# A change to a kernel

A Trainium2 kernel in raw Bass. Each change is traced through the code before it is run; then its result is given, and at the end why.

## The inputs

From the reference program:

~~~python
D_MODEL = 1024
BATCH = 1
SEQ = 512
DEPTH = 1
CTX_LEN = 256
GRID_W = 64
N_MIXERS = 3
ALPHA = (2 * DEPTH) ** 0.25
BETA = (8 * DEPTH) ** -0.25
LN_EPS = 1e-6
RMS_EPS = 1e-6
N_MOD = 6
FFN_HIDDEN = -(-8 * D_MODEL // (3 * 256)) * 256
POOL_WINDOWS = (2, 4, 8, 16)
N_POOL_GROUPS = len(POOL_WINDOWS)
POOL_GROUP_DIM = D_MODEL // N_POOL_GROUPS
HGRN_HEAD_DIM = 128
HGRN_HEADS = D_MODEL // HGRN_HEAD_DIM
HGRN_CHUNK = 64
NA_HEAD_DIM = 64
NA_HEADS = D_MODEL // NA_HEAD_DIM
NA_ROWS = 8
NA_COLS = 16
NA_QBLOCK = 16
NA_KBAND = 32
N_POOL_LAYERS = len(range(0, DEPTH, N_MIXERS))
N_HGRN_LAYERS = len(range(1, DEPTH, N_MIXERS))
N_NA_LAYERS = len(range(2, DEPTH, N_MIXERS))
DEPTH_2 = 2
N_MIXERS_2 = 2
N_MLA_LAYERS = (DEPTH_2 + 1) // N_MIXERS_2
N_HYENA_LAYERS = DEPTH_2 // N_MIXERS_2
MLA_HEADS = 8
QK_NOPE_DIM = 128
QK_ROPE_DIM = 64
V_HEAD_DIM = 128
Q_LORA_RANK = 384
KV_LORA_RANK = 256
MLA_IN_DIM = Q_LORA_RANK + KV_LORA_RANK + QK_ROPE_DIM
ROPE_THETA = 10000.0
def setup_inputs(seed=0):
    out = dict(first_inputs(seed))
    for name, value in second_inputs(seed + 1).items():
        if name != "x":
            out[name + "_2"] = value
    return out
def setup_inputs(seed=0):
    import zlib
    import numpy as np
    out = dict(_drawn_inputs(seed))
    spreads = {}
    factors = {'pool_scale': 8.0,
     'mla_g_q_2': 8.0,
     'mla_g_kv_2': 8.0,
     'hy_freq_2': 3.381,
     'ln2_g_2': 2.762,
     'hy_d_bias_2': 2.853,
     'ln2_b_2': 5.025}
    for name, (base, spread) in spreads.items():
        noise = np.random.default_rng([zlib.crc32(name.encode()), seed]).standard_normal(out[name].shape)
        drawn = base * np.exp(spread * noise) if base else spread * noise
        out[name] = __import__('jax').numpy.asarray(drawn.astype(out[name].dtype))
    for name, factor in factors.items():
        out[name] = (out[name] * factor).astype(out[name].dtype)
    return out
~~~

## The kernel

This version passes the check below. Parts that the changes do not touch are left out, as marked.

~~~python
import math
from contextlib import ExitStack, contextmanager
import numpy as np
import concourse.bass as bass
from concourse import mybir
F32 = mybir.dt.float32
F32R = mybir.dt.float32r
I32 = mybir.dt.int32
ACT = mybir.ActivationFunctionType
ALU = mybir.AluOpType
AX_X = mybir.AxisListType.X
P = 128
T = 512
D = 1024
KD = D // P
# ... lines 16 to 18 left out
HEADS, NOPE, ROPE, VD = 8, 128, 64, 128
RQ, RKV = 384, 256
KQ, KKV = RQ // P, RKV // P
# ... lines 22 to 26 left out
EPS_1, EPS_2, EPS_RMS = 1e-6, 1e-5, 1e-6
HY_EMB, HY_W = 33, 64
SM_SCALE = (NOPE + ROPE) ** -0.5
# ... lines 30 to 49 left out
FIRST_CHUNK = {}
_at = 0
for _name, _n in STREAM:
    FIRST_CHUNK[_name] = _at
    _at += _n
N_CHUNKS = _at
class Val:
    def __init__(self, const, step=0):
        self.const, self.step = const, step
    def __add__(self, n):
        return Val(self.const + n, self.step)
    def __mul__(self, n):
        return Val(self.const * n, self.step * n)
    def half(self):
        assert self.step % 2 == 0
        return Val(self.const // 2, self.step // 2)
    def of(self, loop_index):
        return self.const if not self.step else loop_index * self.step + self.const
class Token:
    def __init__(self, count, val):
        self.count, self.val = count, val
    def before(self):
        assert self.val.step
        return Token(self.count, self.val + -self.val.step)
class Count:
    def __init__(self, handle):
        self.handle, self.val = handle, Val(0)
    def did(self, instruction, by=1):
        instruction.then_inc(self.handle, by)
        self.val = self.val + by
        return Token(self, self.val)
class Program:
# ... lines 82 to 84 left out
        self.raw = [self.count("raw_even"), self.count("raw_odd")]
        self.hi_done, self.lo_done = self.count("hi_done"), self.count("lo_done")
        self.used = self.count("chunk_used")
        self.everything = [self.pe, self.act, self.dve, self.pool, *self.raw, self.hi_done, self.lo_done, self.used]
    def count(self, name):
        return Count(self.ctx.enter_context(self.nc.semaphore("s_" + name)))
    def sb(self, ctx, name, shape, dt=F32):
        return ctx.enter_context(self.nc.sbuf_tensor(name, shape, dt))
    def wait(self, engine, *tokens):
        for t in tokens:
            if t is not None:
                engine.wait_ge(t.count.handle, t.val.of(self.index))
# ... lines 97 to 108 left out
def build_program(nc, a, out):
    ctx = ExitStack()
    with ctx:
        p = Program(nc, ctx)
        PE, SC, VE, GP, SP = nc.tensor, nc.scalar, nc.vector, nc.gpsimd, nc.sync
        pe, act, dve, pool, used = p.pe, p.act, p.dve, p.pool, p.used
        wait = p.wait
        X = p.sb(ctx, "x_residual", [P, KD, T])
        AH = p.sb(ctx, "act_hi", [P, KD, T], F32R)
        AL = p.sb(ctx, "act_lo", [P, KD, T], F32R)
# ... lines 119 to 124 left out
        AFF = p.sb(ctx, "affine", [P, 7, 2, KD])
        ident = p.sb(ctx, "identity", [P, P])
        mean_w = p.sb(ctx, "mean_weights", [P, P])
        ones = p.sb(ctx, "ones", [P, P])
        stat = p.sb(ctx, "stat", [P, 4, 4])
        x_sum = p.sb(ctx, "x_sum", [P, T])
        minus_half = p.sb(ctx, "minus_half", [P, 4])
        ps = ctx.enter_context(nc.psum_tensor("ps", [P, 8, 512], F32))
        def par(name, k=0):
            at, n = PARAMS[name]
            assert k < n
            return PV[:, at + k:at + k + 1]
# ... lines 137 to 139 left out
        def f32(ap):
            return ap.bitcast(F32)
        def tile(buf, k):
            if not isinstance(k, Val) or not k.step:
                return buf[:, k.const if isinstance(k, Val) else k, :]
            return buf[:, bass.ds(k.of(p.index), 1), :].rearrange("p a b -> p (a b)")
        def mm3(o, lh, ll, rh, rl, start, stop, **kw):
            PE.matmul(o, lh, rh, start=start, stop=False, **kw)
            PE.matmul(o, lh, rl, start=False, stop=False, **kw)
            return PE.matmul(o, ll, rh, start=False, stop=stop, **kw)
        stream = a["w_stream"]
        def fetch(c):
            if c.step == 0 and c.const >= N_CHUNKS:
                return
            slot = c.const % 2
            if c.const >= 2:
                wait(SP, Token(p.lo_done, c + -1))
            src = stream[c.const] if not c.step else stream[bass.ds(c.of(p.index), 1)].rearrange("a p n -> (a p) n")
            p.raw[slot].did(SP.dma_start(WR[:, slot, :], src), 16)
        def split(c):
            if c.step == 0 and c.const >= N_CHUNKS:
                return
            slot = c.const % 2
            landed = Token(p.raw[slot], c.half() * 16 + 16)
            if c.const >= 2:
                wait(SC, Token(used, c + -1))
            wait(SC, landed)
            p.hi_done.did(SC.activation(WH[:, slot, :], WR[:, slot, :], ACT.Copy))
            wait(GP, Token(p.hi_done, c + 1))
# ... lines 169 to 173 left out
        def take(c):
            if c.step or c.const + 1 not in early:
                split(c + 1)
            fetch(c + 2)
            wait(PE, Token(p.lo_done, c + 1))
            slot = c.const % 2
            return (WH[:, slot, :].rearrange("p (b m) -> p b m", m=P),
                    WL[:, slot, :].rearrange("p (b m) -> p b m", m=P))
        def take_two(c, tiles):
            blocks, done = [take(c), take(c + 1)], []
            behind = 3
            for k in range(KD + behind):
                for bank, at in ((0, k), (1, k - behind)):
                    if 0 <= at < KD:
                        wh, wl = blocks[bank]
                        if bank == 0:
                            wait(PE, tiles[at])
                        ins = mm3(ps[:, bank, :], wh[:, at, :], wl[:, at, :], AH[:, at, :], AL[:, at, :],
                                  at == 0, at == KD - 1)
                        if at == KD - 1:
                            done.append(used.did(ins))
            return done
# ... lines 196 to 205 left out
        with s1:
            MC = 3
            MW = p.sb(s1, "mod_ring", [P, 4, KD, MC * P])
# ... lines 209 to 239 left out
            wait(VE, cleared, Token(mod_used, Val(4)))
            wait(SC, Token(mod_used, Val(4)))
            wait(SC, got_par)
            got_sc = act.did(SC.activation(sc[:, :], par_all("c"), ACT.Silu))
            def reduce_sin(out_ap, arg, turns, np_):
                t = dve.did(VE.tensor_scalar(turns, arg, INV_2PI, ROUND, ALU.mult, ALU.add))
                wait(VE, t)
                t = dve.did(VE.tensor_scalar(turns, turns, ROUND, None, ALU.subtract))
                for part in (PI2_A, PI2_B, PI2_C):
                    wait(VE, t)
                    t = dve.did(VE.scalar_tensor_tensor(out=arg, in0=turns, scalar=-part, in1=arg,
                                                        op0=ALU.mult, op1=ALU.add))
                wait(VE, t)
                t = dve.did(VE.tensor_scalar(arg, arg, PI_LOW, -PI_LOW, ALU.min, ALU.max))
                if out_ap is None:
                    return t
                wait(SC, t)
                return act.did(SC.activation(out_ap, arg, ACT.Sin))
# ... lines 258 to 276 left out
            wait(GP, th)
            tab_done = pool.did(GP.tensor_tensor(tabl[:, :, :], tabr, f32(tabh[:, :, :]), ALU.subtract))
            def modulate(first, ring):
                for slot in range(2):
                    transfer = first + slot
                    wait(SP, Token(mod_used, transfer + 1))
# ... lines 283 to 285 left out
                for k in range(KD):
                    for slot in range(2):
                        src, dst = MW[:, ring + slot, k, :], macc[:, slot, :]
                        if k == 0:
                            wait(VE, Token(s_mod[ring + slot], s_mod[ring + slot].val),
                                 Token(mod_summed, first + (slot + 1)))
                            ins = VE.tensor_scalar(dst, src, sc[:, 0:1], None, ALU.mult)
                        else:
                            wait(VE, t[slot])
                            ins = VE.scalar_tensor_tensor(out=dst, in0=src, scalar=sc[:, k:k + 1], in1=dst,
# ... lines 296 to 300 left out
            def mod_sum(transfer, slot):
                wait(PE, Token(mod_used, transfer + 5))
# ... lines 303 to 310 left out
            wait(SP, fsd_done)
            for k in range(KD):
                got_x = s_x.did(SP.dma_start(X[:, k, :], a["xT"][k * P:(k + 1) * P, :]), 16)
            with p.loop(2, rises, extra=[s_spec, mod_used, mod_summed, *s_mod]) as order:
# ... lines 315 to 317 left out
                for n in range(2):
                    for kind in range(2):
# ... lines 320 to 327 left out
                        wait(GP, got_before)
# ... lines 329 to 337 left out
                        for q in range(4):
                            engine, count = (GP, pool) if q % 2 == 0 else (VE, dve)
# ... lines 340 to 369 left out
            wait(VE, Token(mod_summed, mod_summed.val))
# ... lines 371 to 388 left out
        def layer_norm(tag, arrived, mean_by_sum, eps, to_a, keep, next_chunk):
            st = ExitStack()
            with st:
                sq = p.sb(st, f"{tag}_squares", [P, 4, T])
                var = p.sb(st, f"{tag}_variance", [P, T])
                val = p.sb(st, f"{tag}_values", [P, KD, T])
# ... lines 395 to 406 left out
                summed = [None] * KD
                for k in range(KD):
                    centred = dve.did(VE.tensor_tensor(X[:, k, :], X[:, k, :], ps[:, 0, :], ALU.subtract))
                    wait(SC, centred, summed[k - 4] if k >= 4 else None)
                    squared = act.did(SC.activation(sq[:, k % 4, :], X[:, k, :], ACT.Square))
                    wait(PE, squared)
                    summed[k] = pe.did(PE.matmul(ps[:, 1, :], mean_w[:, :], sq[:, k % 4, :], start=(k == 0),
                                                 stop=(k == KD - 1)))
                wait(VE, summed[-1])
# ... lines 416 to 422 left out
                wait(GP, t)
# ... lines 424 to 430 left out
                gain, bias = to_a if to_a is not None else keep
                ready, scaled = [], []
                def scale(k, columns, dst):
                    return dve.did(VE.scalar_tensor_tensor(out=dst, in0=X[:, k, :], scalar=columns[:, k:k + 1],
                                                           in1=ps[:, 3, :], op0=ALU.mult, op1=ALU.mult))
                if to_a is None:
                    for k in range(KD):
                        wait(SC, scale(k, gain, val[:, k, :]))
                        ready.append(act.did(SC.activation(X[:, k, :], val[:, k, :], ACT.Identity,
                                                           bias=bias[:, k:k + 1])))
                    return ready
                his = []
                for k in range(KD + 1):
                    if k < KD:
                        scaled.append(scale(k, gain, val[:, k, :]))
                        wait(SC, scaled[k])
                        his.append(act.did(SC.activation(AH[:, k, :], val[:, k, :], ACT.Identity,
                                                         bias=bias[:, k:k + 1])))
# ... lines 449 to 453 left out
                for k in range(KD):
                    if isinstance(keep[0], float):
                        wait(SC, scaled[k])
                        act.did(SC.activation(X[:, k, :], val[:, k, :], ACT.Identity, scale=keep[0],
                                              bias=keep[1][:, k:k + 1]))
                    else:
                        wait(SC, scale(k, keep[0], X[:, k, :]))
                        act.did(SC.activation(X[:, k, :], X[:, k, :], ACT.Identity, bias=keep[1][:, k:k + 1]))
                return ready
        def settle(*engines):
            for engine in engines:
                wait(engine, *(Token(c, c.val) for c in (pe, act, dve, pool)))
# ... lines 466 to 474 left out
        def split_act(dst_hi, dst_lo, src, ready, hi_by=None):
            wait(VE, ready)
            hi = dve.did(VE.tensor_copy(dst_hi, src))
            wait(VE, hi)
            return dve.did(VE.tensor_tensor(dst_lo, src, f32(dst_hi), ALU.subtract))
# ... lines 480 to 485 left out
        def ffn(tag, up, down, conv, a_ready, gate_col):
            st = ExitStack()
            with st:
# ... lines 489 to 495 left out
                def multiply(c, bank, free):
                    wh, wl = take(c)
                    wait(PE, *free)
# ... lines 499 to 502 left out
                def finish_first(j, u, done, free):
                    if conv is None:
                        wait(SC, done, free)
                        return act.did(SC.activation(CG[:, u, :], ps[:, 2 * u, :], ACT.Silu))
                    return conv3(CA[:, u, :], 2 * u, [column(conv, j * 3 + s) for s in range(3)], done, free)
                def finish_second(j, u, first, done):
                    if conv is None:
                        wait(VE, first, done)
# ... lines 511 to 550 left out
                def down_chunk(c, k, first, last_):
                    wh, wl = take(c)
# ... lines 553 to 575 left out
        def out_linear(layer, rh, rl, tiles):
            base = FIRST_CHUNK[layer]
            def one(c, m, s, first):
                wh, wl = take(c)
                out_bank = tile(ps, m)
                for k in range(KD):
                    if first:
                        wait(PE, tiles[k])
                    ins = mm3(out_bank, wh[:, k, :], wl[:, k, :], rh[:, k, :], rl[:, k, :], k == 0, k == KD - 1)
                done = used.did(ins)
                wait(VE, done)
# ... lines 587 to 597 left out
        wait(SP, tab_done)
# ... lines 599 to 602 left out
        with s2:
# ... lines 604 to 609 left out
            for engine in (VE, SC, GP):
                wait(engine, Token(mod_summed, mod_summed.val))
# ... lines 612 to 615 left out
            wait(GP, got_x, got_decay, stage1_dve, clear)
# ... lines 617 to 619 left out
            def window_sum(engine, count, bufs, k, w, t):
                steps = w.bit_length() - 1
                src, lo, hi, width, at = hx[:, k, :], 1, 0, 2, steps % 2
                low_edge, high_edge = 1, L
                while True:
                    dst = bufs[at % 2]
                    wait(engine, t)
                    t = count.did(engine.tensor_tensor(dst[:, low_edge:high_edge],
                                                       src[:, low_edge - lo:high_edge - lo],
                                                       src[:, low_edge + hi:high_edge + hi], ALU.add))
                    if width == w:
                        return dst, t
                    src, lo, hi = dst, width // 2, width // 2
                    low_edge, high_edge = low_edge + lo, high_edge - hi
                    width, at = 2 * width, at + 1
            inputs = {}
            for k in (0, 1, 4, 2, 3, 5, 6, 7):
                t = dve.did(VE.tensor_scalar(hx[:, k, PAD:PAD + T], X[:, k, :], AFF[:, 0, 0, k:k + 1],
                                             MOD[:, k:k + 1], ALU.mult, ALU.add))
                inputs[k] = t
                wait(SC, t)
                scaled[k] = act.did(SC.activation(X[:, k, :], X[:, k, :], ACT.Copy, scale=ALPHA_1))
            def finish_pool(k, total, t, sub_engine, sub_count):
                w = POOL_WINDOWS[k // 2]
                wait(VE, t)
                inside = dve.did(VE.scalar_tensor_tensor(out=df[:, k, :], in0=total[:, PAD:PAD + T], scalar=1.0 / w,
                                                         in1=hx[:, k, PAD:PAD + T], op0=ALU.mult,
                                                         op1=ALU.subtract))
                sides = ((slice(0, PAD), slice(PAD, 2 * PAD)), (slice(T - PAD, T), slice(T, T + PAD)))
                for side, (cols, at) in enumerate(sides):
                    u = dve.did(VE.tensor_tensor(edge[:, 2 * (k // 4) + side, :], total[:, at],
                                                 icnt[:, k // 2, side * PAD:(side + 1) * PAD], ALU.mult))
                for side, (cols, at) in enumerate(sides):
                    wait(VE, u, inside)
                    t = dve.did(VE.tensor_tensor(df[:, k, cols], edge[:, 2 * (k // 4) + side, :], hx[:, k, at],
                                                 ALU.subtract))
                wait(SC, t)
                hi = act.did(SC.activation(AH[:, k, :], df[:, k, :], ACT.Copy))
                wait(sub_engine, hi)
                lows[k] = sub_count.did(sub_engine.tensor_tensor(AL[:, k, :], df[:, k, :], f32(AH[:, k, :]),
                                                                 ALU.subtract))
            narrow = {}
            for k in range(4):
                wait(GP, narrow[k - 1][1] if k else None)
                narrow[k] = window_sum(GP, pool, (scratch_n[:, 0, :], sums_n[:, k, :]), k, POOL_WINDOWS[k // 2],
                                       inputs[k])
            for k in range(4):
                wait(VE, Token(dve, dve.val))
                total, t = window_sum(VE, dve, (scratch_w[:, 0, :], scratch_w[:, 1, :]), 4 + k,
                                      POOL_WINDOWS[2 + k // 2], inputs[4 + k])
                finish_pool(k, *narrow[k], GP, pool)
                finish_pool(4 + k, total, t, VE, dve)
            arrived = []
            for cc in range(2):
                wh, wl = take(Val(cc))
                for g2 in range(2):
                    g = 2 * cc + g2
                    wait(PE, lows[2 * g], lows[2 * g + 1])
                    for m in range(2):
                        for k in range(2):
                            b = (g2 * 2 + m) * 2 + k
                            ins = mm3(ps[:, 2 * g + m, :], wh[:, b, :], wl[:, b, :], AH[:, 2 * g + k, :],
                                      AL[:, 2 * g + k, :], k == 0, k == 1)
                done = used.did(ins)
                wait(VE, done)
                for m in range(4 * cc, 4 * cc + 4):
                    wait(VE, scaled[m])
                    arrived.append(dve.did(VE.scalar_tensor_tensor(out=X[:, m, :], in0=ps[:, m, :],
                                                                   scalar=AFF[:, 0, 1, m:m + 1], in1=X[:, m, :],
                                                                   op0=ALU.mult, op1=ALU.add)))
        ready = layer_norm("n0", arrived, False, EPS_1, (AFF[:, 1, 0, :], AFF[:, 1, 1, :]),
                           (AFF[:, 2, 0, :], AFF[:, 2, 1, :]), FIRST_CHUNK["up_1"])
        for engine in (VE, SC):
            wait(engine, Token(s_spec, s_spec.val))
        arrived = ffn("f0", "up_1", "down_1", None, ready, G2)
        ready = layer_norm("n1", arrived, False, EPS_1, (par_all("ln_g1"), par_all("ln_b1")),
# ... lines 696 to 810 stand in the diff
                    for i, m in enumerate(tiles_of):
                        for k in range(KQ):
                            b = i * KQ + k
                            ins = mm3(ps[:, m, :], wh[:, b, :], wl[:, b, :], AH[:, k, :], AL[:, k, :],
                                      k == 0, k == KQ - 1)
# ... lines 816 to 921 stand in the diff
            heads_done = Token(dve, dve.val)
            arrived = out_linear("mla_out", OH, OL, [heads_done] * KD)
        ready = layer_norm("n2", arrived, True, EPS_2, (par_all("a_g0"), par_all("a_b0")),
                           (ALPHA_2, AFF[:, 4, 1, :]), FIRST_CHUNK["up_2"])
        arrived = ffn("f1", "up_2", "down_2", "conv0", ready, None)
        ready = layer_norm("n3", arrived, False, EPS_2, (par_all("f_g0"), par_all("f_b0")),
                           (ALPHA_2, AFF[:, 5, 1, :]), FIRST_CHUNK["hy_in"])
        s5 = ExitStack()
        with s5:
            U = p.sb(s5, "hy_branches", [P, 24, T])
            YH = p.sb(s5, "hy_product_hi", [P, 2, 4, T], F32R)
            YL = p.sb(s5, "hy_product_lo", [P, 2, 4, T], F32R)
            FH = p.sb(s5, "dft_fwd_hi", [P, 16, P], F32R)
            FL = p.sb(s5, "dft_fwd_lo", [P, 16, P], F32R)
            IH = p.sb(s5, "dft_inv_hi", [P, 8, HALF], F32R)
            IL = p.sb(s5, "dft_inv_lo", [P, 8, HALF], F32R)
            KS = p.sb(s5, "hy_filter", [P, 4, T])
            s_tab, s_xs, s_ks = p.count("tables"), p.count("x_spill"), p.count("filter_load")
            spilled = []
            SP_wait = ready
            kept_all = Token(act, act.val)
            wait(SP, kept_all)
            for k in range(KD):
                spilled = s_xs.did(SP.dma_start(a["x_spill"][k], X[:, k, :]), 16)
            base = FIRST_CHUNK["hy_in"]
            settle(VE, SC, SP)
            def short_conv(m, bank, done):
                return conv3(tile(U, m), bank, [column("hy_short", m * 3 + s) for s in range(3)], done, None)
            def branch(c, m, bank, read):
                wh, wl = take(c)
                wait(PE, read)
                for k in range(KD):
                    ins = mm3(ps[:, bank, :], wh[:, k, :], wl[:, k, :], AH[:, k, :], AL[:, k, :],
                              k == 0, k == KD - 1)
                return short_conv(m, bank, used.did(ins))
            b0, b1 = (short_conv(Val(u), u, done) for u, done in enumerate(take_two(Val(base), ready)))
            with p.loop(11, per(2, act=2, dve=4)):
                for u, b in ((0, b0), (1, b1)):
                    branch(Val(base + 2 + u, 2), Val(2 + u, 2), u, Token(dve, Val(b.val.const, 4)))
            branches = Token(dve, dve.val)
            raw_t = X[:, 0:4, :].rearrange("p a b -> p (a b)")
            raw_i = X[:, 4:8, :].rearrange("p a b -> p (a b)")
            wait(SP, spilled)
            s_tab.did(SP.dma_start(raw_t, a["dft_fwd"].rearrange("p a b -> p (a b)")), 16)
            got_tabs = s_tab.did(SP.dma_start(raw_i, a["dft_inv"].rearrange("p a b -> p (a b)")), 16)
            wait(VE, got_tabs)
            flat = lambda t: t[:, :, :].rearrange("p a b -> p (a b)")
            for raw_, h_, l_ in ((raw_t, FH, FL), (raw_i, IH, IL)):
                tabs_done = split_act(flat(h_), flat(l_), raw_, None)
            def conv_half(order, n, z_ready):
                wait(PE, z_ready)
                zsplit = []
                for q in range(4):
                    for m in range(4):
                        zt_ = U[:, 4 * n + m, :].rearrange("p (t two) -> p two t", two=2)
                        src = zt_[:, q // 2, (q % 2) * P:(q % 2 + 1) * P]
                        ins = PE.transpose(ps[:, q, m * P:(m + 1) * P], src, ident[:, :])
                    t = pe.did(ins)
                    wait(SC, t)
                    hi = act.did(SC.activation(AH[:, 4 + q, :], ps[:, q, :], ACT.Copy))
                    wait(VE, hi)
                    zsplit.append(dve.did(VE.tensor_tensor(AL[:, 4 + q, :], ps[:, q, :], f32(AH[:, 4 + q, :]),
                                                           ALU.subtract)))
                wait(PE, zsplit[-1])
                mult_done = zsplit[-1]
                for f in range(2):
                    wait(SP, mult_done, tabs_done, Token(s_spec, Val(s_spec.val.const)))
                    ks = s_ks.did(SP.dma_start(KS[:, :, :], a["spectra"][order, n, f]), 16)
# ... lines 990 to 997 left out
                    S = lambda i: X[:, i, :]
# ... lines 999 to 1006 left out
                    wait(GP, zpm, ks)
                    pool.did(GP.tensor_tensor(S(6), S(2), KS[:, 1, :], ALU.mult))
                    t = pool.did(GP.tensor_tensor(S(7), S(3), KS[:, 3, :], ALU.mult))
                    wait(GP, t)
# ... lines 1011 to 1013 left out
                    wait(GP, t)
# ... lines 1015 to 1025 left out
                    sums = []
# ... lines 1027 to 1029 left out
                    for i, dst in enumerate((1, 3, 5, 7)):
                        wait(SC, sums[i])
                        hi = act.did(SC.activation(YH[:, f, i, :], S(dst), ACT.Copy))
                        wait(VE, hi)
# ... lines 1034 to 1037 left out
                for m in range(4):
                    for parity in range(2):
                        n_k = 0
                        for f in range(2):
                            for kind in range(2):
                                b = (kind * 2 + parity) * 2 + f
                                cols = slice(m * P, (m + 1) * P)
# ... lines 1045 to 1068 left out
            wait(SP, r1[-1])
# ... lines 1070 to 1073 left out
        ready = layer_norm("n4", arrived, True, EPS_2, (par_all("a_g1"), par_all("a_b1")),
                           (ALPHA_2, AFF[:, 6, 1, :]), FIRST_CHUNK["up_3"])
        arrived = ffn("f2", "up_3", "down_3", "conv1", ready, None)
        done = layer_norm("n5", arrived, False, EPS_2, None, (par_all("f_g1"), par_all("f_b1")), None)
        s_out = p.count("stored")
        for k in range(KD):
            wait(SP, done[k])
            stored = s_out.did(SP.dma_start(out[k * P:(k + 1) * P, :], X[:, k, :]), 16)
        wait(SP, stored)
        wait(SP, Token(s_xs, s_xs.val))
def time_order():
    return np.concatenate([np.arange(0, T, 2), np.arange(1, T, 2)])
def shape_constants():
# ... lines 1087 to 1114 left out
    rope = np.stack([np.tile(inv_freq, 4), np.tile(np.repeat([-1.0, 1.0], ROPE // 2), 2)], 1).astype(f32)
    swap = np.zeros((P, P), f32)
    rows = np.arange(P)
# ... lines 1118 to 1129 left out
def weight_stream(i):
# ... lines 1131 to 1140 left out
    for g in range(N_GROUPS):
        hs = slice(4 * g, 4 * g + 4)
        nope = uq[:, :, hs, :NOPE].reshape(KQ, P, 2, 2, P).transpose(2, 1, 3, 0, 4).reshape(2, P, 2 * KQ * P)
        rope = uq[:, :, hs, NOPE:].reshape(KQ, P, 2, P).transpose(2, 1, 0, 3).reshape(2, P, KQ * P)
# ... lines 1145 to 1164 left out
def lay_out(i):
    cols = {
# ... lines 1167 to 1170 left out
        "g_kv": columns(i["mla_g_kv_2"][0]), "hy_short": taps(i["hy_w_short_2"][0]),
# ... lines 1172 to 1205 left out
~~~

## The check

Each version is built for the chip and then run in the instruction-level simulator with its race detector on. The run must end, and the outputs must be finite and agree with the reference within bounds. A version can fail by a data race, a semaphore race, a deadlock, NaN or inf, wrong values, a read of memory that it has not written, or a refusal by the build. The simulator fills memory that was never written with NaN and refuses most reads of bytes that still belong to an earlier tile.

## Change 1, to the kernel above

~~~diff
--- before.py
+++ after.py
@@ -696,115 +696,142 @@
                            (ALPHA_2, AFF[:, 3, 1, :]), FIRST_CHUNK["mla_in"])
         s4 = ExitStack()
         with s4:
-            OH = p.sb(s4, "heads_hi", [P, HEADS, T], F32R)
-            OL = p.sb(s4, "heads_lo", [P, HEADS, T], F32R)
             cosv = p.sb(s4, "rope_cos", [P, T])
             sinv = p.sb(s4, "rope_sin", [P, T])
             swap = p.sb(s4, "rope_swap", [P, P])
             rc = p.sb(s4, "rope_consts", [P, 2])
             krh = p.sb(s4, "k_rope_hi", [P, T], F32R)
             krl = p.sb(s4, "k_rope_lo", [P, T], F32R)
-            W0 = p.sb(s4, "rope_a", [P, T])
-            W1 = p.sb(s4, "rope_b", [P, T])
-            s_rope = p.count("rope")
-            settle(SP, VE, SC)
-            s_rope.did(SP.dma_start(swap[:, :], a["rope_swap"]), 16)
-            s_rope.did(SP.dma_start(rc[:, :], a["rope_consts"]), 16)
-            s4a = ExitStack()
-            with s4a:
-                LAT = p.sb(s4a, "latents", [P, 6, T])
-                posi = p.sb(s4a, "positions", [P, T], I32)
-                turns = p.sb(s4a, "rope_turns", [P, T])
-                sq2 = p.sb(s4a, "rms_squares", [P, 2, T])
-                got_rope = s_rope.did(SP.dma_start(posi[:, :], a["positions"].broadcast_to([P, T])), 16)
-                wait(VE, got_rope)
-                t = dve.did(VE.tensor_copy(W0[:, :], posi[:, :]))
-                wait(VE, t)
-                t = dve.did(VE.tensor_scalar(W0[:, :], W0[:, :], rc[:, 0:1], None, ALU.mult))
-                wait(VE, t)
-                t = reduce_sin(None, W0[:, :], turns[:, :], P)
-                wait(SC, t)
-                sine = act.did(SC.activation(sinv[:, :], W0[:, :], ACT.Sin))
-                wait(VE, t)
-                t = dve.did(VE.scalar_tensor_tensor(out=turns[:, :], in0=W0[:, :], scalar=-1.0, in1=W0[:, :],
-                                                    op0=ALU.mult, op1=ALU.max))
-                wait(VE, t)
-                t = dve.did(VE.tensor_scalar(turns[:, :], turns[:, :], -1.0, math.pi / 2, ALU.mult, ALU.add))
-                wait(SC, t)
-                cosine = act.did(SC.activation(cosv[:, :], turns[:, :], ACT.Sin))
-                wait(VE, sine)
-                signed = dve.did(VE.tensor_scalar(sinv[:, :], sinv[:, :], rc[:, 1:2], None, ALU.mult))
-                base = FIRST_CHUNK["mla_in"]
-                lat, first_two = [], take_two(Val(base), ready)
-                for m in range(6):
-                    if m < 2:
-                        done = first_two[m]
-                    else:
-                        wh, wl = take(Val(base + m))
-                        for k in range(KD):
-                            ins = mm3(ps[:, m, :], wh[:, k, :], wl[:, k, :], AH[:, k, :], AL[:, k, :],
-                                      k == 0, k == KD - 1)
-                        done = used.did(ins)
-                    wait(SC, done)
-                    lat.append(act.did(SC.activation(LAT[:, m, :], ps[:, m, :], ACT.Copy)))
-                sums, free = [], [None, None]
-                for m in range(KQ + KKV):
-                    group, first = (6, m == 0) if m < KQ else (7, m == KQ)
-                    wait(SC, lat[m], free[m % 2])
-                    t = act.did(SC.activation(sq2[:, m % 2, :], LAT[:, m, :], ACT.Square))
-                    wait(PE, t)
-                    for q in range(4):
-                        ins = PE.matmul(ps[:, group, q:q + 1], sq2[:, m % 2, q * P:(q + 1) * P], ones[:, 0:1],
-                                        start=(first and q == 0), stop=(m in (KQ - 1, KQ + KKV - 1)),
-                                        skip_group_check=True)
-                    free[m % 2] = pe.did(ins)
-                a_lows = []
-                for g, (bank, rank, first, n) in enumerate(((6, RQ, 0, KQ), (7, RKV, KQ, KKV))):
-                    wait(VE, free[0], free[1])
-                    t = dve.did(VE.tensor_scalar(stat[:, 2 * g, :], ps[:, bank, 0:4], 1.0 / rank, EPS_RMS,
-                                                 ALU.mult, ALU.add))
-                    wait(GP, t)
-                    t = pool.did(GP.tensor_tensor(stat[:, 2 * g + 1, :], stat[:, 2 * g, :], minus_half[:, :],
-                                                  ALU.pow))
-                    wait(PE, t, lat[g])
-                    for q in range(4):
-                        ins = PE.matmul(ps[:, g, q * P:(q + 1) * P],
-                                        stat[:, 2 * g + 1, q:q + 1].broadcast_to([P, P]),
-                                        ident[:, :], start=True, stop=True, skip_group_check=True)
-                    t = pe.did(ins)
-                    wait(VE, t, lat[5])
-                    for m in range(first, first + n):
-                        gcol = par("g_q", m) if g == 0 else par("g_kv", m - KQ)
-                        t = dve.did(VE.scalar_tensor_tensor(out=LAT[:, m, :], in0=LAT[:, m, :], scalar=gcol,
-                                                            in1=ps[:, g, :], op0=ALU.mult, op1=ALU.mult))
-                        a_lows.append(split_act(AH[:, m, :], AL[:, m, :], LAT[:, m, :], t))
-                def rotate(bank_swap, src, tmp, dst_hi, dst_lo, ready_tok):
-                    wait(PE, ready_tok, got_rope)
-                    t1 = pe.did(PE.matmul(ps[:, bank_swap, :], swap[:, :], src, start=True, stop=True))
-                    wait(VE, t1, signed)
-                    t2 = dve.did(VE.tensor_tensor(tmp, sinv[:, :], ps[:, bank_swap, :], ALU.mult))
-                    wait(VE, t1, cosine)
-                    t3 = dve.did(VE.tensor_tensor(src, src, cosv[:, :], ALU.mult))
-                    wait(VE, t2, t3)
-                    t4 = dve.did(VE.tensor_tensor(src, src, tmp, ALU.add))
-                    return split_act(dst_hi, dst_lo, src, t4)
-                wait(PE, a_lows[-1])
-                k_rope = rotate(2, LAT[:, 5, :], W1[:, :], krh[:, :], krl[:, :], lat[5])
-                lat_done = k_rope
+            W0 = p.sb(s4, "rope_in", [P, 2, T])
+            W1 = p.sb(s4, "rope_swapped", [P, T])
             QH = p.sb(s4, "q_hi", [P, 6, T], F32R)
             QL = p.sb(s4, "q_lo", [P, 6, T], F32R)
             KH = p.sb(s4, "k_hi", [P, 4, T], F32R)
             KL = p.sb(s4, "k_lo", [P, 4, T], F32R)
             VH = p.sb(s4, "v_hi", [P, 4, T], F32R)
             VL = p.sb(s4, "v_lo", [P, 4, T], F32R)
-            PB = p.sb(s4, "probabilities", [P, 2, T])
+            PB = p.sb(s4, "probabilities", [P, 4, T])
             PTH = p.sb(s4, "probs_t_hi", [P, 4, T], F32R)
             PTL = p.sb(s4, "probs_t_lo", [P, 4, T], F32R)
             sm = p.sb(s4, "softmax_stats", [P, 4, 4])
-            settle(VE, SC, PE)
+            with ExitStack() as s4a:
+                LAT = p.sb(s4a, "latents", [P, 6, T])
+                posi = p.sb(s4a, "positions", [P, T], I32)[:, :]
+                turns = p.sb(s4a, "rope_turns", [P, T])[:, :]
+                sq2 = p.sb(s4a, "rms_squares", [P, 2, T])
+            OH = p.sb(s4, "heads_hi", [P, HEADS, T], F32R)
+            OL = p.sb(s4, "heads_lo", [P, HEADS, T], F32R)
+            s_rope = p.count("rope")
+            settle(SP, VE, SC)
+            s_rope.did(SP.dma_start(swap[:, :], a["rope_swap"]), 16)
+            s_rope.did(SP.dma_start(rc[:, :], a["rope_consts"]), 16)
+            got_rope = s_rope.did(SP.dma_start(posi, a["positions"].broadcast_to([P, T])), 16)
+            angle = W0[:, 0, :]
+            wait(VE, got_rope)
+            t = dve.did(VE.tensor_copy(angle, posi))
+            wait(VE, t)
+            t = dve.did(VE.tensor_scalar(angle, angle, rc[:, 0:1], None, ALU.mult))
+            wait(VE, t)
+            reduced = reduce_sin(None, angle, turns, P)
+            wait(VE, reduced)
+            t = dve.did(VE.scalar_tensor_tensor(out=turns, in0=angle, scalar=-1.0, in1=angle,
+                                                op0=ALU.mult, op1=ALU.max))
+            wait(VE, t)
+            from_quarter = dve.did(VE.tensor_scalar(turns, turns, -1.0, math.pi / 2, ALU.mult, ALU.add))
+            def split_kept(dst_hi, dst_lo, src, ready_tok):
+                wait(SC, ready_tok)
+                hi = act.did(SC.activation(dst_hi, src, ACT.Copy))
+                wait(VE, hi)
+                return dve.did(VE.tensor_tensor(dst_lo, src, f32(dst_hi), ALU.subtract))
+            base = FIRST_CHUNK["mla_in"]
+            lat, squared, summed = [], [], []
+            def sum_squares(m):
+                group, first = (6, m == 0) if m < KQ else (7, m == KQ)
+                wait(PE, squared[m])
+                for q in range(4):
+                    ins = PE.matmul(ps[:, group, q:q + 1], sq2[:, m % 2, q * P:(q + 1) * P], ones[:, 0:1],
+                                    start=(first and q == 0), stop=(m in (KQ - 1, KQ + KKV - 1)),
+                                    skip_group_check=True)
+                summed.append(pe.did(ins))
+            def inverse_rms(g, rank):
+                wait(VE, summed[-1])
+                t = dve.did(VE.tensor_scalar(stat[:, 2 * g, :], ps[:, 6 + g, 0:4], 1.0 / rank, EPS_RMS,
+                                             ALU.mult, ALU.add))
+                wait(GP, t)
+                return pool.did(GP.tensor_tensor(stat[:, 2 * g + 1, :], stat[:, 2 * g, :], minus_half[:, :], ALU.pow))
+            def normalise(g, tiles, gains, inverse):
+                wait(PE, inverse, lat[g])
+                for q in range(4):
+                    ins = PE.matmul(ps[:, g, q * P:(q + 1) * P], stat[:, 2 * g + 1, q:q + 1].broadcast_to([P, P]),
+                                    ident[:, :], start=True, stop=True, skip_group_check=True)
+                wait(VE, pe.did(ins))
+                toks = []
+                for i, m in enumerate(tiles):
+                    wait(VE, lat[m])
+                    toks.append(dve.did(VE.scalar_tensor_tensor(out=LAT[:, m, :], in0=LAT[:, m, :],
+                                                                scalar=par(gains, i), in1=ps[:, g, :],
+                                                                op0=ALU.mult, op1=ALU.mult)))
+                return toks
+            first_two = take_two(Val(base), ready)
+            for m in range(6):
+                if m < 2:
+                    done = first_two[m]
+                else:
+                    wh, wl = take(Val(base + m))
+                    for k in range(KD):
+                        ins = mm3(ps[:, m, :], wh[:, k, :], wl[:, k, :], AH[:, k, :], AL[:, k, :],
+                                  k == 0, k == KD - 1)
+                    done = used.did(ins)
+                wait(SC, done)
+                lat.append(act.did(SC.activation(LAT[:, m, :], ps[:, m, :], ACT.Copy)))
+                if m == 2:
+                    sum_squares(0)
+                    sum_squares(1)
+                if m >= 3:
+                    sum_squares(m - 1)
+                if m < KQ + KKV:
+                    wait(SC, lat[m], summed[m - 2] if m >= 2 else None)
+                    squared.append(act.did(SC.activation(sq2[:, m % 2, :], LAT[:, m, :], ACT.Square)))
+                if m == 3:
+                    wait(SC, reduced)
+                    sine = act.did(SC.activation(sinv[:, :], angle, ACT.Sin))
+                    wait(SC, from_quarter)
+                    cosine = act.did(SC.activation(cosv[:, :], turns, ACT.Sin))
+                    inverse_q = inverse_rms(0, RQ)
+                    wait(VE, sine)
+                    signed = dve.did(VE.tensor_scalar(sinv[:, :], sinv[:, :], rc[:, 1:2], None, ALU.mult))
+                if m == 4:
+                    scaled_q = normalise(0, range(KQ), "g_q", inverse_q)
+            wait(SC, done)
+            inputs = [split_kept(AH[:, m, :], AL[:, m, :], LAT[:, m, :], scaled_q[m]) for m in range(KQ)]
+            inverse_kv = inverse_rms(1, RKV)
+            def swap_halves(bank, src, raw):
+                wait(PE, raw, got_rope)
+                return pe.did(PE.matmul(ps[:, bank, :], swap[:, :], src, start=True, stop=True))
+            def rotate(bank, src, swapped, dst_hi, dst_lo):
+                wait(VE, swapped, signed)
+                t2 = dve.did(VE.tensor_tensor(W1[:, :], sinv[:, :], ps[:, bank, :], ALU.mult))
+                wait(VE, cosine)
+                t3 = dve.did(VE.tensor_tensor(src, src, cosv[:, :], ALU.mult))
+                wait(VE, t2, t3)
+                t4 = dve.did(VE.tensor_tensor(src, src, W1[:, :], ALU.add))
+                return t2, split_act(dst_hi, dst_lo, src, t4)
+            swapped = swap_halves(2, LAT[:, 5, :], lat[5])
+            scaled_kv = normalise(1, range(KQ, KQ + KKV), "g_kv", inverse_kv)
+            inputs += [split_kept(AH[:, m, :], AL[:, m, :], LAT[:, m, :], scaled_kv[m - KQ])
+                       for m in range(KQ, KQ + KKV)]
+            _, k_rope = rotate(2, LAT[:, 5, :], swapped, krh[:, :], krl[:, :])
+            wait(PE, *inputs[:KQ])
             base = FIRST_CHUNK["mla_heads"]
             def head_group(g, base_c):
-                banks_read = {}
+                before_act, before_dve = act.val, dve.val
+                def keep(dst_hi, dst_lo, bank, done):
+                    wait(SC, done)
+                    hi = act.did(SC.activation(dst_hi, ps[:, bank, :], ACT.Copy))
+                    wait(VE, hi)
+                    return dve.did(VE.tensor_tensor(dst_lo, ps[:, bank, :], f32(dst_hi), ALU.subtract))
+                q_kept, raw = [], []
+                wait(PE, Token(act, before_act + -6))
                 for ch in range(4):
                     wh, wl = take(base_c + ch)
                     tiles_of = (2 * ch, 2 * ch + 1) if ch < 2 else (2 + ch,)
@@ -816,106 +843,91 @@
                     done = used.did(ins)
                     for m in tiles_of:
                         if ch < 2:
-                            wait(SC, done)
-                            hi = act.did(SC.activation(QH[:, m, :], ps[:, m, :], ACT.Copy))
-                            wait(VE, hi)
-                            banks_read[m] = dve.did(VE.tensor_tensor(QL[:, m, :], ps[:, m, :], f32(QH[:, m, :]),
-                                                                     ALU.subtract))
+                            q_kept.append(keep(QH[:, m, :], QL[:, m, :], m, done))
                         else:
-                            wait(SC, done, banks_read.get("w0"))
-                            raw = act.did(SC.activation(W0[:, :], ps[:, m, :], ACT.Copy))
-                            banks_read["w0"] = rotate(6, W0[:, :], W1[:, :], QH[:, m, :], QL[:, m, :], raw)
+                            wait(SC, done, Token(dve, before_dve))
+                            raw.append(act.did(SC.activation(W0[:, m - 4, :], ps[:, m, :], ACT.Copy)))
+                wait(PE, Token(dve, before_dve))
+                swapped = swap_halves(6, W0[:, 0, :], raw[0])
+                rope0 = rotate(6, W0[:, 0, :], swapped, QH[:, 4, :], QL[:, 4, :])
                 wh, wl = take(base_c + 4)
-                wait(PE, *[banks_read[m] for m in range(4)])
+                wait(PE, q_kept[-1], *inputs[KQ:])
                 for h in range(4):
                     for k in range(KKV):
                         ins = mm3(ps[:, h, :], wh[:, h * KKV + k, :], wl[:, h * KKV + k, :], AH[:, KQ + k, :],
                                   AL[:, KQ + k, :], k == 0, k == KKV - 1)
                 done = used.did(ins)
-                kread = []
-                for h in range(4):
-                    wait(SC, done)
-                    hi = act.did(SC.activation(KH[:, h, :], ps[:, h, :], ACT.Copy))
-                    wait(VE, hi)
-                    kread.append(dve.did(VE.tensor_tensor(KL[:, h, :], ps[:, h, :], f32(KH[:, h, :]), ALU.subtract)))
+                k_kept = [keep(KH[:, h, :], KL[:, h, :], h, done) for h in range(4)]
+                swapped = swap_halves(7, W0[:, 1, :], raw[1])
+                rope1 = rotate(7, W0[:, 1, :], swapped, QH[:, 5, :], QL[:, 5, :])
                 slot = (base_c + 5).const % 2
                 take(base_c + 5)
-                vread = []
-                wait(PE, banks_read["w0"])
                 for q in range(4):
                     bank = 4 + q
+                    wait(PE, (raw[0], raw[1], rope0[0], rope1[0])[q])
                     for k in range(KKV):
                         cols = slice(q * P, (q + 1) * P)
                         ins = mm3(ps[:, bank, :], AH[:, KQ + k, cols], AL[:, KQ + k, cols],
                                   WH[:, slot, k * T:(k + 1) * T], WL[:, slot, k * T:(k + 1) * T],
                                   k == 0, k == KKV - 1)
                 done = used.did(ins)
+                v_kept = [keep(VH[:, q, :], VL[:, q, :], 4 + q, done) for q in range(4)]
+                exps, probs, transposed, result_read = {}, {}, {}, {}
+                def score(h, q):
+                    rows = slice((h % 2) * ROPE, (h % 2) * ROPE + ROPE)
+                    cols = slice(q * P, (q + 1) * P)
+                    wait(PE, exps.get((h - 1, q)))
+                    mm3(ps[:, q, :], QH[:, h, cols], QL[:, h, cols], KH[:, h, :], KL[:, h, :], True, False)
+                    scored = pe.did(mm3(ps[:, q, :], QH[rows, 4 + h // 2, cols], QL[rows, 4 + h // 2, cols],
+                                        krh[rows, :], krl[rows, :], False, True))
+                    wait(VE, scored)
+                    t = dve.did(VE.tensor_reduce(sm[:, q, 0:1], ps[:, q, :], AX_X, ALU.max))
+                    wait(VE, t)
+                    t = dve.did(VE.tensor_scalar(sm[:, q, 1:2], sm[:, q, 0:1], -SM_SCALE, None, ALU.mult))
+                    wait(SC, t, transposed.get((h - 1, q)))
+                    exps[h, q] = act.did(SC.activation(PB[:, q, :], ps[:, q, :], ACT.Exp, bias=sm[:, q, 1:2],
+                                                       scale=SM_SCALE, accum_out=sm[:, q, 2:3]))
+                def divide(h, q):
+                    wait(VE, exps[h, q])
+                    t = dve.did(VE.reciprocal(sm[:, q, 3:4], sm[:, q, 2:3]))
+                    wait(VE, t)
+                    probs[h, q] = dve.did(VE.tensor_scalar(PB[:, q, :], PB[:, q, :], sm[:, q, 3:4], None, ALU.mult))
+                wait(PE, k_kept[-1], rope1[1])
                 for q in range(4):
-                    wait(SC, done)
-                    hi = act.did(SC.activation(VH[:, q, :], ps[:, 4 + q, :], ACT.Copy))
-                    wait(VE, hi)
-                    vread.append(dve.did(VE.tensor_tensor(VL[:, q, :], ps[:, 4 + q, :], f32(VH[:, q, :]),
-                                                          ALU.subtract)))
-                wait(PE, kread[-1], vread[-1])
-                score_read = {}
-                pt_read = {}
-                pv_done = {}
-                o_read = {}
-                p_free = {}
+                    score(0, q)
+                    if q:
+                        divide(0, q - 1)
+                divide(0, 3)
+                kept, results = {}, None
+                wait(PE, v_kept[-1])
                 for h in range(4):
-                    rows = slice((h % 2) * ROPE, (h % 2) * ROPE + ROPE)
-                    scores = []
                     for q in range(4):
-                        cols = slice(q * P, (q + 1) * P)
-                        wait(PE, score_read.get(q))
-                        mm3(ps[:, q, :], QH[:, h, cols], QL[:, h, cols], KH[:, h, :], KL[:, h, :], True, False)
-                        ins = mm3(ps[:, q, :], QH[rows, 4 + h // 2, cols], QL[rows, 4 + h // 2, cols],
-                                  krh[rows, :], krl[rows, :], False, True)
-                        scores.append(pe.did(ins))
-                    pts = []
-                    for q in range(4):
-                        n = 4 * h + q
-                        slot = n % 2
-                        wait(VE, scores[q])
-                        t = dve.did(VE.tensor_reduce(sm[:, q, 0:1], ps[:, q, :], AX_X, ALU.max))
-                        wait(VE, t)
-                        t = dve.did(VE.tensor_scalar(sm[:, q, 1:2], sm[:, q, 0:1], -SM_SCALE, None, ALU.mult))
-                        wait(SC, t, p_free.get(slot))
-                        e = act.did(SC.activation(PB[:, slot, :], ps[:, q, :], ACT.Exp, bias=sm[:, q, 1:2],
-                                                  scale=SM_SCALE, accum_out=sm[:, q, 2:3]))
-                        score_read[q] = e
-                        wait(VE, e)
-                        t = dve.did(VE.reciprocal(sm[:, q, 3:4], sm[:, q, 2:3]))
-                        wait(VE, t)
-                        t = dve.did(VE.tensor_scalar(PB[:, slot, :], PB[:, slot, :], sm[:, q, 3:4], None, ALU.mult))
-                        bank = 4 + slot
-                        wait(PE, t, pt_read.get(bank))
+                        bank = 4 + q % 2
+                        wait(PE, probs[h, q], kept.get(bank))
                         for kt in range(4):
-                            ins = PE.transpose(ps[:, bank, kt * P:(kt + 1) * P], PB[:, slot, kt * P:(kt + 1) * P],
+                            ins = PE.transpose(ps[:, bank, kt * P:(kt + 1) * P], PB[:, q, kt * P:(kt + 1) * P],
                                                ident[:, :])
-                        t = pe.did(ins)
-                        p_free[slot] = t
+                        transposed[h, q] = pe.did(ins)
                         cols = slice(q * P, (q + 1) * P)
                         src = ps[:, bank, :].rearrange("p (k q) -> p k q", k=4)
-                        wait(SC, t, pv_done.get("last"))
+                        wait(SC, transposed[h, q], results)
                         hi = act.did(SC.activation(PTH[:, :, cols], src, ACT.Copy))
                         wait(VE, hi)
-                        pt_read[bank] = dve.did(VE.tensor_tensor(PTL[:, :, cols], src, f32(PTH[:, :, cols]),
-                                                                 ALU.subtract))
+                        kept[bank] = dve.did(VE.tensor_tensor(PTL[:, :, cols], src, f32(PTH[:, :, cols]),
+                                                              ALU.subtract))
+                        if h < 3:
+                            if q:
+                                divide(h + 1, q - 1)
+                            score(h + 1, q)
+                    if h < 3:
+                        divide(h + 1, 3)
                     bank = 6 + h % 2
-                    wait(PE, pt_read[4], pt_read[5], o_read.get(bank))
+                    wait(PE, kept[4], kept[5], result_read.get(bank))
                     for kt in range(4):
                         ins = mm3(ps[:, bank, :], VH[:, kt, h * P:(h + 1) * P], VL[:, kt, h * P:(h + 1) * P],
                                   PTH[:, kt, :], PTL[:, kt, :], kt == 0, kt == 3)
-                    pv_done["last"] = pe.did(ins)
-                    wait(SC, pv_done["last"])
-                    oh, ol = tile(OH, g + h), tile(OL, g + h)
-                    hi = act.did(SC.activation(oh, ps[:, bank, :], ACT.Copy))
-                    wait(VE, hi)
-                    o_read[bank] = dve.did(VE.tensor_tensor(ol, ps[:, bank, :], f32(oh), ALU.subtract))
-                wait(PE, o_read[6], o_read[7])
-                wait(SC, pv_done["last"])
-                wait(VE, pv_done["last"])
+                    results = pe.did(ins)
+                    result_read[bank] = keep(tile(OH, g + h), tile(OL, g + h), bank, results)
             with p.loop(N_GROUPS, per(6, pe=2 + 4 * (4 + 4 + 1), act=4 + 2 + 4 + 4 + 4 * (4 + 4 + 1),
                                       dve=4 + 2 * 5 + 4 + 4 + 4 * (4 * 5 + 1))):
                 head_group(Val(0, 4), Val(base, 6))
~~~

### Trace

1. The diff, hunk by hunk.
- Allocation: OH and OL move behind a scope holding LAT, posi, turns and sq2 that closes at once. W0 becomes `[P, 2, T]` and PB `[P, 4, T]`.
- Latents: the angle code, `sum_squares`, `inverse_rms` and `normalise` are interleaved with the six projections. Banks 0 to 7, `stat` and `sq2` are touched.
- Splits: `split_kept` puts the high half on ScalarE. `rotate` is divided into `swap_halves` and the vector part. `settle(VE, SC, PE)` before the head groups is gone, replaced by `wait(PE, *inputs[:KQ])`.
- Head group: `keep`, `before_act`, `before_dve`, and `Token(act, before_act + -6)` are new. W0 slots are 0 and 1; rope swaps use banks 6 and 7.
- Attention: score of head h+1 is interleaved with the transposes of head h. PB is indexed by q, and results use banks 6 and 7.

2. Space. Named permanent buffers: X, AH, AL 49152 bytes per partition, affine through minus_half 448+512+512+512+64+2048+16 = 4112. If WR, WH and WL are two slots of 1024 floats each, 24576. The s4 scope holds cos and sin 4096, swap 512, rc 8, krh/krl 4096, W0 4096, W1 2048, Q 24576, K 16384, V 16384, PB 8192, PT 16384, sm 64, OH/OL 32768: 129608. The sum is 207448 against about 212,800, which leaves about 5,400 for PV, MOD and other tables whose lines are left out. No refusal is shown.

3. Does the overlay of LAT under OH corrupt anything? LAT 12 KiB, posi 2, turns 2 and sq2 4 lie where OH and OL may lie. The first OH write is `keep(tile(OH, g + h), ...)`, on ScalarE after `results`. PE issued `results` after `wait(PE, k_kept[-1], rope1[1])`, a VectorE token later than k_rope, the last LAT reader. The sq2 readers are earlier PE instructions. The lifetimes are separated. OH is read only after it is written.

4. Latent sequence by hand. m=0: lat0, square 0. m=1: lat1, square 1. m=2: lat2, sums 0 and 1, square 2 waits summed[0]. m=3: lat3, sum 2, square 3 waits summed[1]; `inverse_rms(0)` waits summed[2]. m=4: lat4, sum 3, square 4. m=5: lat5, sum 4. Sums 3 and 4 use bank 7, so the bank 6 read does not meet them. `inverse_rms(1)` waits summed[4]. `normalise(0)` waits lat[0] before writing bank 0. No cycle appears.

5. AH and AL are rewritten for the latents. `wait(SC, done)` covers the m=5 matmuls, and AL follows `wait(VE, hi)`. That reuse is ordered.

6. Semaphore totals per trip. PE: 2 swaps, 16 scores, 16 transposes, 4 results = 38, equal to 2+36. ACT: 4+2+4+4+16+16+4 = 50, equal. DVE: 4+10+4+4, then 16 times (2 score, 2 divide, 1 low) plus 4 = 106, equal. The loop constants agree.

7. What does `before_act + -6` mean at the second trip? The last ACT increments of trip 0 are: exp(3,3), keep of head 2, four PTH copies of head 3, keep of head 3. Six follow exp(3,3), so the token equals its completion. Banks 0 to 3 are free. Banks 4 and 5 were covered by `wait(PE, kept[4], kept[5], ...)`. Banks 6 and 7 wait for `before_dve`. The second trip is sound.

8. The first trip is different. ACT order before it: ..., square 4, lat5, three q highs, two kv highs. With N the total, lat5 is N-5, so N-6 is square 4. It covers none of the late bank readers. PE has separately waited lat[5] in `swap_halves(2, ...)`, so the LAT copies are covered. The VectorE readers remain to be checked.

9. Bank 1. `normalise(1, ...)` makes PE write `ps[:, 1, :]`, and VectorE then reads it twice as `in1=ps[:, g, :]` to make scaled_kv. VectorE order is: q lows (`inputs[:KQ]`), inverse_kv scalar, scaled_kv, kv lows, k rotation. PE order is: swap into bank 2, broadcast into bank 1, `wait(PE, *inputs[:KQ])`, the N-6 token, take, then ch 0 matmuls into banks 0 and 1. The `inputs[:KQ]` tokens precede scaled_kv on VectorE. Is there a hidden order through `take(base_c)`? PE waits lo_done of chunk base_c, whose split was issued by the previous take (or earlier), before the input highs on ScalarE. Its ScalarE part therefore does not follow scaled_kv. The split for base_c+1 does follow, but ch 0 does not need it. So the ch 0 write of bank 1, with m=1, has no ordering after the VectorE reads of the normalising row.

10. Bank 2. `rotate(2, LAT[:, 5, :], swapped, ...)` has VectorE read `ps[:, 2, :]` for t2 after the kv lows. At ch 1, tiles 2 and 3, PE writes bank 2. The PE wait is lo_done for base_c+1, which passes through ScalarE behind the kv highs and so orders scaled_kv, but not t2. `inputs[KQ:]` appears only at `wait(PE, q_kept[-1], *inputs[KQ:])`, after ch 3. The bank 2 write is likewise unordered with t2. The removed `settle(VE, SC, PE)` formerly closed both.

11. Could the loop itself close them? The body of `p.loop` is left out. The printed code uses absolute counts with steps, has explicit cross-trip tokens, and places a PE wait just before the loop; nothing printed is a barrier. The PSUM page of the Trainium skill says the hardware does not arbitrate two engines in the same bank and quadrant, so only a semaphore would order these.

12. Remaining places. W0 slots: raw waits `before_dve`, covering earlier rotations. V banks 4 to 7 wait raw[0], raw[1], rope0[0], rope1[0], each the reader of its bank. PB[q] is rewritten by exp(h+1,q) only after transposed(h,q). Bank q is rewritten by score(h+1,q) after exps(h,q), itself after the max reduction. PTH waits `results` before being rewritten. All of these are ordered.

13. Weighing. Steps 9 and 10 give two unordered PSUM write-after-read pairs at the first trip, banks 1 and 2. Bank 1 is met first. In practice bank 0's nine matmuls probably give VectorE time, so values would likely be right, but a detector working on ordering should report it. The doubt is an unseen barrier in the loop. The forecast is a data race between PE and VectorE on bank 1 at the start of the head groups.

Verdict before the run: it fails with a data race (chance of passing: 20 in 100).

### Result

The version failed with a data race.

~~~text
PsumBankConflict: PSUM bank conflict (core 0): DVE READ(ps) and the earlier PE WRITE(ps) both use PSUM bank 1, partitions 0-31, and nothing orders them: the earlier instruction is PE instruction #2146 and engine DVE is only synchronized with PE instructions through #2128.
Prior Instruction I-3013 :  PE Matmult out=[dt.float32@ps_set+512:[[4096, 128], [1, 512]]] in=[dt.float32r@act_hi_set+1024:[[4096, 128], [1, 512]], dt.float32r@w_lo_set+640:[[2048, 128], [1, 128]]] start_tensor_calc=False stop_tensor_calc=True tile_size=(128, 128) tile_position=(0, 0)  update:S[s_chunk_used]++1
Current Instruction I-2914 : DVE TensorScalarPtr wait:S[s_act]>=145 out=[dt.float32@latents_set+1536:[[3072, 128], [1, 512]]] in=[dt.float32@latents_set+1536:[[3072, 128], [1, 512]], dt.float32@params_set+99:[[517, 128], [1, 1]], dt.float32@ps_set+512:[[4096, 128], [1, 512]]] op0=AluOpType.mult reverse0=False op1=AluOpType.mult reverse1=False apply_transpose=False is_tensor_scalar_addr=False is_scalar_tensor_tensor=True is_tensor_tensor_scan=False negate_second_output=False  update:S[s_dve]++1
~~~

## Trying a fix

Step 9 found it. PE #2146 is chunk 0's last matmul for m=1, 18 past #2128, the last broadcast matmul; I-2914 is the normalising read for LAT tile 3. Step 10 names bank 2's pair. One wait on t2 orders both, being VectorE's later read.

~~~diff
--- before.py
+++ after.py
@@ -821,6 +821,6 @@
             inputs += [split_kept(AH[:, m, :], AL[:, m, :], LAT[:, m, :], scaled_kv[m - KQ])
                        for m in range(KQ, KQ + KKV)]
-            _, k_rope = rotate(2, LAT[:, 5, :], swapped, krh[:, :], krl[:, :])
-            wait(PE, *inputs[:KQ])
+            k_bank_read, k_rope = rotate(2, LAT[:, 5, :], swapped, krh[:, :], krl[:, :])
+            wait(PE, k_bank_read)
             base = FIRST_CHUNK["mla_heads"]
             def head_group(g, base_c):
~~~

The t2 count follows the q lows, both `scaled_kv` reads and the kv lows on VectorE, so PE enters the head groups with banks 0 to 2 read. No increment is added, so the loop counts stand, and no buffer grows. Everything t2 needs is issued before the new wait, so no cycle arises. The remaining risk is a second fault hidden behind the first, in the loop or in left-out lines; the cross-trip waits recount as sound. Chance of passing: 85 in 100.

The patched version passed the check.

The pass confirms that the two-line patch leaves no fault that the check finds; it was not run on a chip. Bank 2's share of the repair was not tested alone. The patch cures the fault but orders more than bank 1 needs: all of ch 0, bank 0's product for m = 0 included, now follows the kv lows and t2, so its overlap with the kv normalising is given up. The later `*inputs[KQ:]` wait is now redundant.

## Why change 1 failed

The deciding rule is in the PSUM page of the Trainium skill: accesses by two engines are to be guarded by semaphore per bank and quadrant, because the chip does not arbitrate. Before the change, `settle(VE, SC, PE)` made PE wait for all vector work issued ahead of the head groups. A chip is harmed: an overlap raises `PSUM_COLLISION`, and a finished PE write gives VectorE q sums in place of the inverse RMS.

The trace in hindsight. The forecast was right, and step 9 decided it. Steps 7 and 8, recounted, hold: six ACT increments follow exp(3,3), and N-6 is square 4 on the first trip. The loop totals 38, 50 and 106 also hold.

Step 13 is false in "VectorE time, so values would likely be right": the message has the last matmul into bank 1 before VectorE's read.

Step 11 rested on the left-out loop body; the result settles that no barrier there orders this pair. Step 2 assumed the weight ring sizes; the version reached the simulator. Step 10's bank 2 pair follows from the code, but no run shows it by itself. The patched version orders it, since PE waits for t2 before ch 0.

To carry over. When a full `settle` before a loop is replaced by chosen tokens, list for each PSUM bank its last VectorE or ScalarE reader before the loop and find the PE wait that follows that reader before the first trip's write. A relative token such as `before_act + -6` may name the right event only from the second trip on.
